# A change to a kernel

A Trainium2 kernel in raw Bass. Each change is traced through the code before it is run; then its result is given, and at the end why.

## The inputs

From the reference program:

~~~python
D_MODEL = 1024
BATCH = 1
SEQ = 1024
DEPTH = 1
DEC_BATCH = 8
DEC_SEQ = 16
PAST_LEN = 256
CHUNK = 64
HEAD_DIM = 64
D_MIX = D_MODEL
D_FOX = D_MIX // 4
H_FOX = D_FOX // HEAD_DIM
D_BAND = D_MIX // 4
H_BAND = D_BAND // HEAD_DIM
D_LRU = D_MIX // 2
LRU_BLOCKS = 8
LRU_BW = D_LRU // LRU_BLOCKS
LRU_CONV = 4
RGLRU_C = 8.0
BAND_PREV = 8
BAND_LEN = (BAND_PREV + 1) * CHUNK
BAND_KEEP = BAND_PREV * CHUNK
REL_CLIP = 128
N_REL = REL_CLIP + CHUNK
D_FF = 3 * D_MODEL
FFN_CONV = 3
FOX_QBLOCK = 128
RMS_EPS = 1e-6
NEG_INF = -1e30
ATTN_SCALE = HEAD_DIM ** -0.5
SPLIT_SIZES = (D_FOX, D_FOX, D_FOX, H_FOX, D_LRU, D_LRU, D_BAND, D_BAND, D_BAND)
N_IN = 3 * D_FOX + H_FOX + 2 * D_LRU + 3 * D_BAND
kernel_name = 'hybrid_streaming_encoder_step'
~~~

The reference program's inputs, by name, type and shape:

~~~text
x_prompt: float32 [1, 1024, 1024]
x_sample: float32 [8, 16, 1024]
cache_fox_k: float32 [1, 8, 256, 4, 64]
cache_fox_v: float32 [1, 8, 256, 4, 64]
cache_fox_logf: float32 [1, 8, 256, 4]
cache_band_k: float32 [1, 8, 256, 4, 64]
cache_band_v: float32 [1, 8, 256, 4, 64]
state_lru_h: float32 [1, 8, 512]
state_lru_conv: float32 [1, 8, 3, 512]
state_ffn_conv: float32 [1, 8, 2, 3072]
norm_g: float32 [1, 4, 1024]
w_in: float32 [1, 1024, 2564]
b_forget: float32 [1, 4]
lru_conv_w: float32 [1, 4, 512]
lru_conv_b: float32 [1, 512]
lru_wa: float32 [1, 8, 64, 64]
lru_ba: float32 [1, 512]
lru_wx: float32 [1, 8, 64, 64]
lru_bx: float32 [1, 512]
lru_lambda: float32 [1, 512]
rel_bias: float32 [1, 4, 192]
w_out: float32 [1, 1024, 1024]
w_up: float32 [1, 1024, 6144]
ffn_conv_w: float32 [1, 3, 3072]
ffn_conv_b: float32 [1, 3072]
w_down: float32 [1, 3072, 1024]
~~~

## The kernel

This version passes the check below. Parts that the changes do not touch are left out, as marked.

~~~python
from contextlib import ExitStack
import concourse.bass as bass
from concourse import mybir
F32 = mybir.dt.float32
F32R = mybir.dt.float32r
BF16 = mybir.dt.bfloat16
ALU = mybir.AluOpType
ACT = mybir.ActivationFunctionType
AX = mybir.AxisListType
P = 128
D = 1024
KD = D // P
SEQ = 1024
NPT = SEQ // P
NS, TS = 8, 16
T = SEQ + NS * TS
NT = T // P
CW = T // 3
PAST = 256
CHUNK, HD = 64, 64
H = 4
DH = H * HD
# ... lines 23 to 34 left out
START = 3e38
SK = PAST + TS
# ... lines 37 to 47 left out
UNITS = [("x", C_X), ("x", C_X + 256), ("y", C_Y), ("y", C_Y + 256), ("fk", C_FK), ("fv", C_FV),
# ... lines 49 to 52 left out
def projection_outputs():
    outs = []
    for u, (kind, _) in enumerate(UNITS):
        first = {"x": 2 * u, "y": 2 * (u - 2)}.get(kind, 0)
        outs += [(kind, u, first + c) for c in range(3 if kind in KV else 2)]
    for j, after in enumerate(GATES_AFTER):
        at = outs.index(after) + 1
# ... lines 60 to 62 left out
OUTS = projection_outputs()
NO = len(OUTS)
KV_OUTS = [n for n, out in enumerate(OUTS) if out[0] in KV]
# ... lines 66 to 78 stand in the diff
    first = max(0, step[2] - 4)
    return first, step[2] - first + 1
def stage_stores():
    lots = []
    for kind in KV:
# ... lines 84 to 100 left out
    return sum(len(STORES[q]) for q in range(s + 1) if q % 2 == slot)
# ... lines 102 to 105 left out
        self.eng, self.sem, self.base, self.n = eng, sem, 0, 0
# ... lines 107 to 110 left out
def encoder_step(nc, i, o):
    with ExitStack() as ctx:
        def sb(name, shape, dt=F32, stack=ctx):
            return stack.enter_context(nc.sbuf_tensor(name, shape, dt))
        def sem(name):
            return ctx.enter_context(nc.semaphore(name))
# ... lines 117 to 122 left out
        stat = sb("stat", [P, 320])
# ... lines 124 to 126 left out
        with ExitStack() as s:
            kt_f = sb("kt_f", [P, 2, T], F32, s)
            kt_b = sb("kt_b", [P, 2, T], F32, s)
# ... lines 130 to 141 left out
        with ExitStack() as s:
            w_hi = sb("w_hi", [P, 3, 2048], F32R, s)
            w_lo = sb("w_lo", [P, 3, 2048], F32R, s)
        with ExitStack() as s:
            cache_k = sb("cache_k", [P, NS, 2, DH], F32, s)
            cache_v = sb("cache_v", [P, NS, 2, DH], F32, s)
            kt_s = sb("kt_s", [P, NS, 2, PAST], F32, s)
# ... lines 149 to 162 left out
        mix = sb("mix", [P, KD, T])
# ... lines 164 to 173 left out
        with ExitStack() as s:
            probs = sb("probs", [P, 2, 1024], F32, s)
            probs_t = sb("probs_t", [P, 2, 1024], F32, s)
            k_rows = sb("k_rows", [P, NT, DH], F32, s)
# ... lines 178 to 183 stand in the diff
            wx_hi = sb("wx_hi", [P, 2048], F32R, s)
            wx_lo = sb("wx_lo", [P, 2048], F32R, s)
            x_res = sb("x_res", [P, D], F32, s)
            x1 = sb("x1", [P, D], F32, s)
            y2 = sb("y2", [P, D], F32, s)
        fa_rows = probs_t[0:H, :, :].rearrange("p a b -> p (a b)")[:, 0:T]
        cum_rows = probs[0:H, 0, 0:SEQ]
        one_rows = probs[0:H, 1, 0:SEQ]
        rel_rows = k_rows[:, 0:6, :].rearrange("p a b -> p (a b)").rearrange("p (h c) -> p h c", h=H)
        state_rows = probs_t[:, 1, 512:1024]
        PS = ctx.enter_context(nc.psum_tensor("PS", [P, 8, 512], F32))
        x1_dram = nc.dram_tensor("x1_scratch", [T, D], F32, kind="Internal").ap()
        cum_dram = nc.dram_tensor("cum_scratch", [H, SEQ], F32, kind="Internal").ap()
        rel_dram = nc.dram_tensor("rel_scratch", [P, H * 384], F32, kind="Internal")
        kv_dram = {k + "_scr": nc.dram_tensor(k + "_scratch", [T, DH], F32, kind="Internal").ap() for k in ("bk", "bv")}
        kv_out = {}
        for kind, name in (("fk", "fox_k"), ("fv", "fox_v"), ("bk", "band_k"), ("bv", "band_v")):
# ... lines 201 to 218 left out
        lru_hist = chan[:, 2, 0:96].rearrange("p (b k j) -> p b k j", k=LH, j=LT)
        ffn_const = chan[:, 1, 0:96]
        ffn_hist = chan[:, 3:6, :].rearrange("p s c -> p (s c)").rearrange("p (b k j) -> p b k j", k=FH, j=FT)
# ... lines 222 to 228 stand in the diff
        TMP = 88
        chan_loaded = sem("chan_loaded")
        chan_turned = sem("chan_turned")
# ... lines 232 to 247 left out
        w_lo_ready = sem("w_lo_ready")
# ... lines 249 to 271 left out
        cum_ready = sem("cum_ready")
        cum_stored = sem("cum_stored")
        cum_loaded = sem("cum_loaded")
        bf_loaded = sem("bf_loaded")
        clogf_loaded = sem("clogf_loaded")
        rel_loaded = sem("rel_loaded")
        rel_filled = sem("rel_filled")
        rel_stored = sem("rel_stored")
# ... lines 280 to 286 stand in the diff
        state_used = sem("state_used")
        rows_ready = sem("rows_ready")
        q_blocks_ready = sem("q_blocks_ready")
# ... lines 290 to 300 stand in the diff
        x1_ready = sem("x1_ready")
        x1_sq = sem("x1_sq")
        y2_ready = sem("y2_ready")
# ... lines 304 to 324 left out
        ffn_turned = sem("ffn_turned")
        ffn_rows_ready = sem("ffn_rows_ready")
        stored = sem("stored")
# ... lines 328 to 335 stand in the diff
            return PS[:, b0:b0 + 2, :].rearrange("p b (k c) -> p (b k) c", c=P)
        block = ctx.enter_context(nc.Block())
        @block.sync
        def _(sp):
            for t in range(3):
                sp.dma_start(x_in[:, t, :], rows_of(xp, xs, t)).then_inc(x_loaded[t], 16)
                if t == 0:
                    sp.dma_start(gains[:, 0, :], i["norm_g"][0, 0:1, :].to_broadcast([P, D]))\
                      .then_inc(gain_loaded, 16)
            def load_half(r, dst, src):
                if r >= 2:
                    sp.wait_ge(w_lo_ready, r - 1)
                sp.dma_start(dst, src).then_inc(raw_loaded[r % 2], 16)
            def load_in(r):
                c0 = UNITS[r // 2][1]
                k0 = 4 * (r % 2)
# ... lines 352 to 355 left out
            for t in range(3, NT):
                sp.wait_ge(y_ready, t - 2)
                sp.dma_start(x_in[:, t % 3, :], rows_of(xp, xs, t)).then_inc(x_loaded[t % 3], 16)
# ... lines 359 to 363 left out
            for q in range(8):
                r = R_OUT + q
                h, k0 = q // 4, 2 * (q % 4)
                load_half(r, raw[:, r % 2, :].rearrange("p (k c) -> p k c", k=2),
                          w_out[k0 * P:(k0 + 2) * P, h * 512:(h + 1) * 512].rearrange("(k p) c -> p k c", p=P))
            sp.wait_ge(y_ready, NT)
            for g in range(2):
                sp.dma_start(gains[:, g, :], i["norm_g"][0, 1 + g:2 + g, :].to_broadcast([P, D]))\
# ... lines 372 to 378 stand in the diff
            def load_group(g, r0):
                for c in range(FG):
                    for half in range(2):
                        r = 2 * c + half
                        sp.wait_ge(w_lo_ready, r0 + r - 1)
                        sp.dma_start(raw[:, r % 2, :].rearrange("p (k c) -> p k c", k=KD),
                                     w_up[:, bass.ds(g * (FG * P) + (half * DFF + c * P), P)]
                                     .rearrange("(k p) c -> p k c", p=P)).then_inc(raw_loaded[r % 2], 16)
                for k in range(FG):
                    sp.wait_ge(w_lo_ready, r0 + 4 + k - 1)
# ... lines 389 to 392 left out
            sp.wait_ge(y2_ready, NT)
            sp.dma_start(gains[:, 0, :], i["norm_g"][0, 3:4, :].to_broadcast([P, D])).then_inc(gain3_loaded, 16)
            sp.wait_ge(x1_stored, 16 * NT)
            sp.wait_ge(val_done, FT)
            sp.dma_start(x1_back[:, :, :], x1_dram.rearrange("(c p) d -> p c d", p=P)).then_inc(x1_loaded, 16)
            for t in range(NT):
                sp.wait_ge(y_final, t + 1)
                sp.dma_start(rows_of(yp, ys, t), f_acc[:, t, :]).then_inc(y_stored, 16)
            sp.wait_ge(y_stored, 16 * NT)
        @block.gpsimd
        def _(pool):
# ... lines 404 to 427 left out
            for k, name in enumerate(("lru_wa", "lru_wx")):
                src = i[name][0].rearrange("(j two) d e -> two d j e", two=2)
# ... lines 430 to 432 left out
            for s, lot in enumerate(STORES):
                pool.wait_ge(out_used, KV_OUTS[s] + 1)
                for name, t0, n, c in lot:
                    dst = kv_dram.get(name)
                    if dst is None:
                        dst = kv_out[name]
# ... lines 439 to 448 left out
            pool.dma_start(k_rows[:, 0:NPT, :], tile_rows(kv_out["fk_p"], 0, NPT)).then_inc(k_loaded, 16)
            pool.dma_start(k_rows[:, NPT:NT, :], tile_rows(kv_out["fk_s"], 0, 1)).then_inc(k_loaded, 16)
            pool.dma_start(v_f[:, 0:NPT, :], tile_rows(kv_out["fv_p"], 0, NPT)).then_inc(v_loaded, 16)
            pool.dma_start(v_f[:, NPT:NT, :], tile_rows(kv_out["fv_s"], 0, 1)).then_inc(v_loaded, 16)
# ... lines 453 to 455 left out
            pool.affine_select(out=upper[:, :], in_=upper[:, :], compare_op=ALU.is_ge, fill=0.0, base=0,
                               pattern=[[1, SK]], channel_multiplier=-1).then_inc(att_tables, 1)
# ... lines 458 to 463 left out
            future = logf_new[:, 0:2, :].rearrange("p a c -> p (a c)").rearrange("p (g c) -> p g c", g=NS)
            step(pool.memset(future, BIG))
            pool.affine_select(out=future, in_=future, compare_op=ALU.is_gt, fill=0.0, base=0,
# ... lines 467 to 479 stand in the diff
            pool.dma_start(o["fox_logf_s"].rearrange("l b s h -> (l b s) h"), logf[:, NPT, :]).then_inc(stored, 16)
            pool.wait_ge(cum_ready, 1)
            pool.dma_start(cum_dram, cum_rows).then_inc(cum_stored, 16)
            pool.wait_ge(cum_stored, 16)
            pool.dma_start(cum_b[:, :, :], cum_dram.rearrange("(a h) c -> a h c", a=1).to_broadcast([P, H, SEQ]))\
                .then_inc(cum_loaded, 16)
            pool.wait_ge(turned_used, N_TURN_K)
# ... lines 487 to 494 left out
            for b2 in range(2):
                for h in range(H):
                    src = bass.AP(rel_dram, 127 + h * 384, [[pitch - 1, TS], [1, P + TS]])
                    row = 64 * b2 + TS * h
                    pool.dma_start(band_bias_s[row:row + TS, P:SK], src).then_inc(rel_skewed, 16)
            pool.dma_start(k_rows[:, :, :], tile_rows(kv_dram["bk_scr"], 0, NT)).then_inc(k_loaded, 16)
            pool.dma_start(v_b[:, :, :], tile_rows(kv_dram["bv_scr"], 0, NT)).then_inc(v_loaded, 16)
            pool.wait_ge(rows_ready, 1)
            for name, r0, n in (("lru_h_p", 0, 1), ("lru_h_s", 1, NS)):
# ... lines 504 to 511 stand in the diff
            pool.wait_ge(x1_loaded, 16)
            for t in range(NT):
                pool.wait_ge(f_normed, t + 1)
                pool.tensor_tensor(f_acc[:, t, :], f_acc[:, t, :], x1_back[:, t, :], ALU.add).then_inc(y_final, 1)
# ... lines 516 to 520 left out
        def _(act):
            step = Chain(act, act_step)
            def norm_hi(t):
                act.wait_ge(x_turned, t + 1)
                act.activation(act_hi[:, :, t * P:(t + 1) * P], turned_x(t), ACT.Copy).then_inc(hi_ready, 1)
            def split_hi(r, dst):
                act.wait_ge(raw_loaded[r % 2], 16 * (r // 2 + 1))
                act.activation(dst, raw[:, r % 2, :], ACT.Copy).then_inc(w_hi_ready, 1)
            def split_unit_half(u, half):
                split_hi(2 * u + half, w_hi[:, u % 3, half * 1024:(half + 1) * 1024])
            for t in range(NT):
                act.wait_ge(x_loaded[t % 3], 16 * (t // 3 + 1))
                step(act.activation(square0[:, :], x_in[:, t % 3, :], ACT.Square,
                                    accum_out=stat[:, SS0 + t:SS0 + t + 1]))
                if t == 0:
                    act.wait_ge(eps_ready, 1)
                act.activation(stat[:, RM0 + t:RM0 + t + 1], stat[:, SS0 + t:SS0 + t + 1], ACT.Sqrt,
                               scale=1.0 / D, bias=stat[:, EPSC:EPSC + 1]).then_inc(rms_ready, 1)
# ... lines 539 to 553 left out
            for n, (kind, u, j) in enumerate(OUTS):
# ... lines 555 to 587 left out
                elif kind in KV:
# ... lines 589 to 591 left out
                    act.activation(stage[:, staged % 2, :, :], banks[:, :, 0:DH], ACT.Copy).then_inc(out_used, 1)
                    staged += 1
                elif kind in ("fq", "bq"):
                    act.wait_ge(conv_ready, LT)
                    act.wait_ge(out_done, n + 1)
                    act.activation(mix[:, (0 if kind == "fq" else 6) + j, :].rearrange("p (b c) -> p b c", b=3),
                                   banks[:, :, 0:CW], ACT.Copy, scale=QS).then_inc(out_used, 1)
# ... lines 599 to 611 left out
            act.activation(state_rows[0:36, :], PS[0:36, 7, :], ACT.Copy).then_inc(rows_ready, 1)
            def used_batch(q, dst, width):
                act.wait_ge(turned, q + 1)
                act.activation(dst, PS[:, q % 4, 0:width], ACT.Copy).then_inc(turned_used, 1)
            def key_batches(q0, kt):
                for q in range(N_TURN_K):
# ... lines 618 to 663 stand in the diff
                               PS[:, 4:6, :].rearrange("p b (k c) -> p (b k) c", c=P), ACT.Copy).then_inc(h2_hi, 1)
            for t in range(NT):
                s0 = 2 * (t % 2)
                act.wait_ge(mixed, t + 1)
                step(act.activation(PS[:, 6:8, :], PS[:, s0:s0 + 2, :], ACT.Square,
                                    accum_out=stat[:, SS1 + t:SS1 + t + 1]))
                act.activation(stat[:, SS1 + t:SS1 + t + 1], stat[:, SS1 + t:SS1 + t + 1], ACT.Sqrt, scale=1.0 / D,
                               bias=stat[:, EPSC:EPSC + 1]).then_inc(mix_sq, 1)
                act.wait_ge(x1_ready, t + 1)
                step(act.activation(PS[:, 6:8, :].rearrange("p b c -> p (b c)"), x1[:, :], ACT.Square,
                                    accum_out=stat[:, SS2 + t:SS2 + t + 1]))
                act.activation(stat[:, SS2 + t:SS2 + t + 1], stat[:, SS2 + t:SS2 + t + 1], ACT.Sqrt, scale=1.0 / D,
                               bias=stat[:, EPSC:EPSC + 1]).then_inc(x1_sq, 1)
# ... lines 677 to 683 left out
            act.wait_ge(mixed, NT)
# ... lines 685 to 720 left out
            for t in range(NT):
# ... lines 722 to 725 left out
                step(act.activation(square3[:, :], f_acc[:, t, :], ACT.Square,
                                    accum_out=stat[:, SS3 + t:SS3 + t + 1]))
                act.activation(stat[:, SS3 + t:SS3 + t + 1], stat[:, SS3 + t:SS3 + t + 1], ACT.Sqrt, scale=1.0 / D,
                               bias=stat[:, EPSC:EPSC + 1]).then_inc(f_sq, 1)
        @block.vector
        def _(dve):
# ... lines 732 to 746 left out
            def norm_lo(t):
                dve.wait_ge(hi_ready, t + 1)
                cols = slice(t * P, (t + 1) * P)
                subtract(act_lo[:, :, cols], turned_x(t), act_hi[:, :, cols]).then_inc(lo_ready, 1)
            def split_lo(r, hi, lo):
                dve.wait_ge(w_hi_ready, r + 1)
                subtract(lo, raw[:, r % 2, :], hi).then_inc(w_lo_ready, 1)
# ... lines 754 to 866 left out
            def spread_queries(tile0):
                for h in range(H):
                    t, rows = h // 2, slice(64 * (h % 2), 64 * (h % 2) + 64)
                    last = dve.tensor_copy(q_blocks[rows, :, t, TS * h:TS * (h + 1)],
                                           mix[rows, tile0 + t, SEQ:T].rearrange("p (b c) -> p b c", b=NS))
                last.then_inc(q_blocks_ready, 1)
# ... lines 873 to 878 left out
            def band_tables():
                dve.wait_ge(rel_skewed, 16 * (1 + 2 * H))
                step(dve.tensor_scalar(band_bias[:, :, BANDW - 256:], band_bias[:, :, BANDW - 256:], -1.0, None,
                                       ALU.mult))
# ... lines 883 to 885 left out
                dve.memset(band_bias[64:P, :, 0:CHUNK], BIG)
                step(dve.tensor_scalar(band_bias_s[:, P:SK], band_bias_s[:, P:SK], -1.0, None, ALU.mult))
# ... lines 888 to 893 stand in the diff
                    w, bias = SK, band_bias_s[:, :]
                elif st[0] == "pf":
                    w = P * key_blocks(st)[1]
                    bias = cum_b[:, st[1], 0:w]
# ... lines 898 to 930 stand in the diff
                        c0 = SEQ + 2 * TS * st[1]
                        last = dve.tensor_copy(
                            mix[rows, tile0 + t, c0:c0 + 2 * TS].rearrange("p (b c) -> p b c", b=2),
# ... lines 934 to 966 stand in the diff
                cols = slice(t * P, (t + 1) * P)
                dve.wait_ge(mix_sq, t + 1)
                inv = stat[:, SS1 + t:SS1 + t + 1]
                step(dve.reciprocal(inv, inv))
                if t >= 1:
                    dve.wait_ge(x1_stored, 16 * t)
                step(dve.scalar_tensor_tensor(x1[:, :], PS[:, s0:s0 + 2, :].rearrange("p b c -> p (b c)"), inv,
                                              gains[:, 0, :], ALU.mult, ALU.mult))
                dve.wait_ge(res_loaded, 16 * (t + 1))
                dve.tensor_tensor(x1[:, :], x1[:, :], x_res[:, :], ALU.add).then_inc(x1_ready, 1)
                dve.wait_ge(x1_sq, t + 1)
                inv = stat[:, SS2 + t:SS2 + t + 1]
# ... lines 979 to 985 left out
            dve.wait_ge(mixed, NT)
            for t in range(NT):
                for half in range(2):
                    dve.memset(f_acc[:, t, half * 512:(half + 1) * 512], 0.0).then_inc(added, 1)
            step(dve.memset(gate_pad[:, 0:FH], 0.0))
            def split_group_half(r, k):
                cols = slice((k % 2) * 1024, (k % 2 + 1) * 1024)
                dve.wait_ge(w_hi_ready, r + 1)
                subtract(w_lo[:, k // 2, cols], raw[:, k % 2, :], w_hi[:, k // 2, cols]).then_inc(w_lo_ready, 1)
# ... lines 995 to 1049 left out
            def finish(t):
                dve.wait_ge(f_sq, t + 1)
                inv = stat[:, SS3 + t:SS3 + t + 1]
# ... lines 1053 to 1063 left out
        def _(pe):
            bank_cols = lambda b, w: PS[:, b, 0:w]
            def turn(out, in_, rows=P):
                return pe.transpose(out, in_, ident[0:rows, 0:rows])
# ... lines 1068 to 1149 left out
            def key_batches(q0, need):
                pe.wait_ge(k_loaded, need)
                for q in range(q0, q0 + N_TURN_K):
                    ct, part = (q - q0) // 3, (q - q0) % 3
                    if q >= 4:
                        pe.wait_ge(turned_used, q - 3)
# ... lines 1156 to 1176 stand in the diff
                    k0, nk = key_blocks(st)
                    for b in range((nk + 3) // 4):
                        n_b = min(4, nk - 4 * b)
                        c0 = (k0 + 4 * b) * P
                        diag = st[0] == "pf" and b == (nk - 1) // 4
                        last = pe.matmul(PS[:, 2 * s + b, 0:n_b * P], mix[rows, tile, q * P:(q + 1) * P],
                                         kt[rows, t, c0:c0 + n_b * P], start=True, stop=not diag)
                        if diag:
                            last = pe.matmul(PS[:, 2 * s + b, (n_b - 1) * P:n_b * P], ident_b[:, :], cmask_b[:, :],
                                             start=False, stop=True)
                else:
                    kt = kt_f if st[0] == "sf" else kt_b
                    for b2 in range(2):
                        b = 2 * st[1] + b2
                        out = PS[64 * b2:64 * b2 + 64, 2 * s, :]
                        fox = st[0] == "sf"
                        for t in range(2):
                            last = pe.matmul(out[:, 0:PAST], q_blocks[:, b, t, :], kt_s[:, b, t, :],
                                             start=t == 0, stop=(t == 1 and not fox))
                        if fox:
                            pe.matmul(out[:, 0:PAST], logf_rows[:, 2 * b, :], upper[:, 0:PAST], start=False, stop=False)
                            last = pe.matmul(out[:, P:PAST], logf_rows[:, 2 * b + 1, :], upper[:, 0:P],
                                             start=False, stop=True)
                        c0 = SEQ + TS * b
                        for t in range(2):
                            last = pe.matmul(out[:, PAST:SK], q_blocks[:, b, t, :], kt[:, t, c0:c0 + TS],
                                             start=t == 0, stop=(t == 1 and not fox))
                        if fox:
                            pe.matmul(out[:, PAST:SK], logf_rows[:, 2 * b, :], upper[:, PAST:SK], start=False, stop=False)
                            pe.matmul(out[:, PAST:SK], logf_rows[:, 2 * b + 1, :], upper[:, P:P + TS],
                                      start=False, stop=False)
# ... lines 1208 to 1235 stand in the diff
                        for b2 in range(2):
                            b = 2 * st[1] + b2
                            out = PS[:, 6 + s, (2 * t + b2) * 64:(2 * t + b2 + 1) * 64]
                            for k in range(3):
                                vals = cache_v[:, b, k, t * P:(t + 1) * P] if k < 2 else v[:, NPT, t * P:(t + 1) * P]
# ... lines 1241 to 1274 stand in the diff
                    pe.wait_ge(h2_lo, t)
                for k in range(KD):
                    last = turn(PS[:, 4 + k // 4, (k % 4) * P:(k % 4 + 1) * P], y2[:, k * P:(k + 1) * P])
                last.then_inc(y2_turned, 1)
            def wout_tile(part, h, k):
# ... lines 1280 to 1292 stand in the diff
                                             wout_tile(wp, h, k), start=(m == 0 and k == 0),
                                             stop=(m == 2 and k == KD - 1))
                last.then_inc(mixed, 1)
# ... lines 1296 to 1299 left out
            def down(g, q, ks):
                t, cols = q // 2, slice((q % 2) * 512, (q % 2 + 1) * 512)
# ... lines 1302 to 1313 left out
            def ffn_group(g, is_last):
                for c in range(FG):
                    j = g * FG + c
                    for half in range(2):
                        pe.wait_ge(w_lo_ready, g * 6 + (R_FFN + 2 * c + half + 1))
                        if c == 0:
                            pe.wait_ge(added, g * 18 + (13, 16)[half])
                        else:
                            pe.wait_ge((gate_evac, f_ready)[half], j)
                        w = [x[:, c, half * 1024:(half + 1) * 1024].rearrange("p (k c) -> p k c", k=KD)
                             for x in (w_hi, w_lo)]
                        channels_out(3 * half, lambda part, k: w[part][:, k, :])\
                            .then_inc((gate_done, val_done)[half], 1)
# ... lines 1327 to 1379 left out
~~~

## The check

Each version is built for the chip and then run in the instruction-level simulator with its race detector on. The run must end, and the outputs must be finite and agree with the reference within bounds. A version can fail by a data race, a semaphore race, a deadlock, NaN or inf, wrong values, a read of memory that it has not written, or a refusal by the build. The simulator fills memory that was never written with NaN and refuses most reads of bytes that still belong to an earlier tile.

## Change 1, to the kernel above

~~~diff
--- before.py
+++ after.py
@@ -66,13 +66,26 @@
 def last_output(u):
     return max(n for n, o in enumerate(OUTS) if o[1] == u)
 def attention_steps():
-    steps = [("pf", h, i) for i in range(NPT) for h in range(H)]
-    steps += [("sf", p) for p in range(NS // 2)]
-    steps += [("pb", h, i) for i in range(NPT) for h in range(H)]
-    steps += [("sb", p) for p in range(NS // 2)]
-    return steps
+    fox = [("pf", h, i) for i in range(NPT) for h in range(H)]
+    band = [("pb", h, i) for i in range(NPT) for h in range(H)]
+    pairs = range(NS // 2)
+    def with_keys(steps):
+        n = len(steps) - 2 * len(pairs)
+        mixed = [x for p in pairs for x in (("kt", p), steps[n + 2 * p], steps[n + 2 * p + 1])]
+        return steps[:n] + mixed
+    return (with_keys(fox) + [("sf", p) for p in pairs] + with_keys(band[:16]) + [("sb", p) for p in pairs]
+            + band[16:])
 STEPS = attention_steps()
 NSTEP = len(STEPS)
+REAL = [n for n, st in enumerate(STEPS) if st[0] != "kt"]
+COUNT = {n: r for r, n in enumerate(REAL)}
+NREAL = len(REAL)
+SAMPLE = [n for n in REAL if STEPS[n][0][0] == "s"]
+KEY_TURNS = [n for n, st in enumerate(STEPS) if st[0] == "kt"]
+FIRST = {kind: min(n for n in REAL if STEPS[n][0] == kind) for kind in ("pf", "sf", "pb", "sb")}
+LAST = {kind: max(n for n in REAL if STEPS[n][0] == kind) for kind in ("pf", "sf", "pb", "sb")}
+PAIRS = [n for n in REAL if STEPS[n][0][0] == "p" and STEPS[n][1] % 2 == 1]
+OUT_SPLITS = [LAST["sb"] + 4 + 2 * q for q in range(6)]
 def key_blocks(step):
     if step[0] == "pf":
         return 0, step[2] + 1
@@ -178,6 +191,7 @@
             fox_mask_s = sb("fox_mask_s", [P, SK], F32, s)
             band_bias_s = sb("band_bias_s", [P, SK], F32, s)
             upper = sb("upper", [P, SK], F32, s)
+            out_rows = sb("out_rows", [P, 2, P], F32, s)
             logf = sb("logf", [P, NT, H], F32, s)
             cache_logf = sb("cache_logf", [P, 2 * NS, H], F32, s)
         with ExitStack() as s:
@@ -222,7 +236,7 @@
         SS0, RM0, RR0 = 0, 9, 18
         SP4 = 28
         EPSC = 32
-        RMIN, RSUM, RINV = 40, 42, 44
+        RMIN, RSUM, RINV = 34, 38, 44
         SS1, SS2, SS3 = 48, 57, 66
         BF_ = 76
         BLK = 80
@@ -280,7 +294,8 @@
         rel_skewed = sem("rel_skewed")
         k_loaded = sem("k_loaded")
         v_loaded = sem("v_loaded")
-        cache_loaded = sem("cache_loaded")
+        cache_k_loaded = sem("cache_k_loaded")
+        cache_v_loaded = sem("cache_v_loaded")
         turned = sem("turned")
         turned_used = sem("turned_used")
         state_turned = sem("state_turned")
@@ -290,11 +305,13 @@
         scores_ready = sem("scores_ready")
         scores_used = sem("scores_used")
         exp_ready = sem("exp_ready")
-        probs_ready = sem("probs_ready")
+        sample_probs_ready = sem("sample_probs_ready")
         probs_turned = sem("probs_turned")
         probs_t_ready = sem("probs_t_ready")
         att_out = sem("att_out")
         att_out_used = sem("att_out_used")
+        pair_turned = sem("pair_turned")
+        pair_used = sem("pair_used")
         res_loaded = sem("res_loaded")
         mixed = sem("mixed")
         mix_sq = sem("mix_sq")
@@ -328,8 +345,6 @@
         R_OUT = 2 * NU
         R_FFN = R_OUT + 8
         N_TURN_K = 6
-        SEGMENTS = [("pf", 2 * N_TURN_K), ("sf", NS), ("pb", 0), ("sb", NS)]
-        seg_steps = [[n for n, s_ in enumerate(STEPS) if s_[0] == kind] for kind, _ in SEGMENTS]
         FIRST_SPLITS = (2, 3)
         def turned_x(t):
             b0 = 6 - 2 * (t % 2)
@@ -372,7 +387,7 @@
                   .then_inc(gain2_loaded, 16)
             for t in range(NT):
                 if t == 0:
-                    sp.wait_ge(att_out_used, NSTEP)
+                    sp.wait_ge(pair_used, len(PAIRS))
                 else:
                     sp.wait_ge(x1_ready, t)
                 sp.dma_start(x_res[:, :], rows_of(xp, xs, t)).then_inc(res_loaded, 16)
@@ -467,13 +482,13 @@
                                pattern=[[TS, NS], [1, TS]], channel_multiplier=-1).then_inc(att_tables, 1)
             pool.dma_start(cache_logf[:, :, :].rearrange("p (b k) h -> p b k h", k=2),
                            i["cache_fox_logf"][0].rearrange("b (k p) h -> p b k h", p=P)).then_inc(clogf_loaded, 16)
-            def load_caches(k_name, v_name):
-                for dst, name in ((cache_k, k_name), (cache_v, v_name)):
-                    src = i[name][0].rearrange("b (k p) h d -> p b k (h d)", p=P)
-                    for half in range(2):
-                        pool.dma_start(dst[:, 4 * half:4 * half + 4, :, :], src[:, 4 * half:4 * half + 4])\
-                            .then_inc(cache_loaded, 16)
-            load_caches("cache_fox_k", "cache_fox_v")
+            def load_cache(dst, name, loaded):
+                src = i[name][0].rearrange("b (k p) h d -> p b k (h d)", p=P)
+                for half in range(2):
+                    pool.dma_start(dst[:, 4 * half:4 * half + 4, :, :], src[:, 4 * half:4 * half + 4])\
+                        .then_inc(loaded, 16)
+            load_cache(cache_k, "cache_fox_k", cache_k_loaded)
+            load_cache(cache_v, "cache_fox_v", cache_v_loaded)
             pool.wait_ge(logf_ready, 1)
             pool.dma_start(o["fox_logf_p"].rearrange("l b (c p) h -> p (l b c) h", p=P), logf[:, 0:NPT, :])\
                 .then_inc(stored, 16)
@@ -504,8 +519,10 @@
                 pool.dma_start(o[name].rearrange("l b c -> (l b) c"), state_rows[r0:r0 + n, :]).then_inc(stored, 16)
             for name, r0, n in (("lru_conv_p", 9, LH), ("lru_conv_s", 12, NS * LH)):
                 pool.dma_start(o[name].rearrange("l b k c -> (l b k) c"), state_rows[r0:r0 + n, :]).then_inc(stored, 16)
-            pool.wait_ge(att_out, seg_steps[1][-1] + 1)
-            load_caches("cache_band_k", "cache_band_v")
+            pool.wait_ge(scores_ready, KEY_TURNS[NS // 2 - 1] + 1)
+            load_cache(cache_k, "cache_band_k", cache_k_loaded)
+            pool.wait_ge(att_out, COUNT[LAST["sf"]] + 1)
+            load_cache(cache_v, "cache_band_v", cache_v_loaded)
             for t in range(NT):
                 pool.wait_ge(x1_ready, t + 1)
                 pool.dma_start(x1_dram[t * P:(t + 1) * P, :], x1[:, :]).then_inc(x1_stored, 16)
@@ -618,46 +635,44 @@
                     ct, part = q // 3, q % 3
                     n = 4 if part < 2 else 1
                     used_batch(q0 + q, kt[:, ct, part * 512:part * 512 + n * P], n * P)
-            def cache_batches(q0):
-                for b in range(NS):
-                    used_batch(q0 + b, kt_s[:, b, :, :].rearrange("p t c -> p (t c)"), 512)
             def widths(n):
                 st = STEPS[n]
                 return SK if st[0][0] == "s" else P * key_blocks(st)[1]
-            def turned_back(n):
-                act.wait_ge(probs_turned, n + 1)
-                if n >= 2:
-                    act.wait_ge(att_out, n - 1)
-                if n == 1:
+            def turned_back(r):
+                n = REAL[r]
+                act.wait_ge(probs_turned, r + 1)
+                if r >= 2:
+                    act.wait_ge(att_out, r - 1)
+                if r == 1:
                     act.wait_ge(stored, 16 * 6)
                 w = 3 * P if STEPS[n][0][0] == "s" else widths(n)
-                act.activation(probs_t[:, n % 2, 0:w], PS[:, 4:6, :].rearrange("p b c -> p (b c)")[:, 0:w], ACT.Copy)\
+                act.activation(probs_t[:, r % 2, 0:w], PS[:, 4:6, :].rearrange("p b c -> p (b c)")[:, 0:w], ACT.Copy)\
                    .then_inc(probs_t_ready, 1)
-            q0 = 0
-            for (kind, batches), steps in zip(SEGMENTS, seg_steps):
-                if kind == "pf":
-                    key_batches(0, kt_f)
-                    key_batches(N_TURN_K, kt_b)
-                elif batches:
-                    cache_batches(q0)
-                q0 += batches
-                for n in steps:
-                    act.wait_ge(scores_used, n + 1)
-                    act.activation(probs[:, n % 2, 0:widths(n)], probs[:, n % 2, 0:widths(n)], ACT.Exp, scale=-1.0,
-                                   bias=stat[:, RMIN + n % 2:RMIN + n % 2 + 1],
-                                   accum_out=stat[:, RSUM + n % 2:RSUM + n % 2 + 1]).then_inc(exp_ready, 1)
-                    if n > steps[0]:
-                        turned_back(n - 1)
-                turned_back(steps[-1])
-            for q in range(8):
-                dst = w_hi[:, q // 2, (q % 2) * 1024:(q % 2 + 1) * 1024] if q < 6 else \
-                    wx_hi[:, (q - 6) * 1024:(q - 5) * 1024]
+            def out_split(q):
                 if q == 0:
-                    act.wait_ge(att_out_used, NSTEP)
-                split_hi(R_OUT + q, dst)
+                    act.wait_ge(att_out, COUNT[LAST["sb"]] + 1)
+                split_hi(R_OUT + q, w_hi[:, q // 2, (q % 2) * 1024:(q % 2 + 1) * 1024])
+            key_batches(0, kt_f)
+            key_batches(N_TURN_K, kt_b)
+            for r, n in enumerate(REAL):
+                act.wait_ge(scores_used, n + 1)
+                if r >= 4:
+                    act.wait_ge(att_out_used, r - 3)
+                act.activation(probs[:, r % 2, 0:widths(n)], probs[:, r % 2, 0:widths(n)], ACT.Exp, scale=-1.0,
+                               bias=stat[:, RMIN + r % 2:RMIN + r % 2 + 1],
+                               accum_out=stat[:, RSUM + r % 4:RSUM + r % 4 + 1]).then_inc(exp_ready, 1)
+                if r >= 1:
+                    turned_back(r - 1)
+                if n in OUT_SPLITS:
+                    out_split(OUT_SPLITS.index(n))
+            turned_back(NREAL - 1)
+            act.wait_ge(pair_used, len(PAIRS))
             for t in range(NT):
                 act.activation(act_hi[:, :, t * P:(t + 1) * P], mix[:, :, t * P:(t + 1) * P], ACT.Copy)\
                    .then_inc(hi_ready, 1)
+                if t == 0:
+                    for q in (6, 7):
+                        split_hi(R_OUT + q, wx_hi[:, (q - 6) * 1024:(q - 5) * 1024])
             def h2_half(t):
                 act.wait_ge(y2_turned, t + 1)
                 act.activation(act_hi[:, :, t * P:(t + 1) * P],
@@ -888,6 +903,13 @@
                 step(dve.tensor_copy(band_bias_s[:, 0:P], band_bias_s[:, P:P + 1].to_broadcast([P, P])))
             def take_scores(n):
                 st, s = STEPS[n], n % 2
+                src = PS[:, 2 * s:2 * s + 2, :].rearrange("p b c -> p (b c)")
+                dve.wait_ge(scores_ready, n + 1)
+                if st[0] == "kt":
+                    dve.tensor_copy(kt_s[:, 2 * st[1]:2 * st[1] + 2, :, :].rearrange("p b t c -> p (b t c)"), src)\
+                        .then_inc(scores_used, 1)
+                    return
+                r = COUNT[n]
                 if st[0] == "sf":
                     w, bias = SK, fox_mask_s[:, :]
                 elif st[0] == "sb":
@@ -898,33 +920,31 @@
                 else:
                     w = P * key_blocks(st)[1]
                     bias = band_bias[:, st[1], BANDW - w:BANDW]
-                dve.wait_ge(scores_ready, n + 1)
-                if n >= 2:
-                    dve.wait_ge(probs_turned, n - 1)
-                src = PS[:, 2 * s:2 * s + 2, :].rearrange("p b c -> p (b c)")[:, 0:w]
-                dve.tensor_tensor_reduce(out=probs[:, s, 0:w], in0=src, in1=bias, scale=1.0, scalar=START,
-                                         op0=ALU.add, op1=ALU.min, accum_out=stat[:, RMIN + s:RMIN + s + 1])\
-                   .then_inc(scores_used, 1)
-            def normalise(n):
-                st, s = STEPS[n], n % 2
-                inv = stat[:, RINV + s:RINV + s + 1]
+                if r >= 2:
+                    dve.wait_ge(probs_turned, r - 1)
+                dve.tensor_tensor_reduce(out=probs[:, r % 2, 0:w], in0=src[:, 0:w], in1=bias, scale=1.0, scalar=START,
+                                         op0=ALU.add, op1=ALU.min,
+                                         accum_out=stat[:, RMIN + r % 2:RMIN + r % 2 + 1]).then_inc(scores_used, 1)
+            def invert_sum(r):
+                inv = stat[:, RINV + r % 2:RINV + r % 2 + 1]
+                dve.wait_ge(exp_ready, r + 1)
+                step(dve.reciprocal(inv, stat[:, RSUM + r % 4:RSUM + r % 4 + 1]))
+                return inv
+            def normalise_sample(r):
+                st, s = STEPS[REAL[r]], r % 2
+                step(dve.memset(probs[:, s, 512:512 + P], 0.0))
+                inv = invert_sum(r)
+                for b2 in range(2):
+                    rows, c0 = slice(64 * b2, 64 * b2 + 64), 512 + TS * (2 * st[1] + b2)
+                    dve.tensor_scalar(probs[rows, s, c0:c0 + TS], probs[rows, s, PAST:SK],
+                                      stat[rows, RINV + s:RINV + s + 1], None, ALU.mult)
+                dve.tensor_scalar(probs[:, s, 0:PAST], probs[:, s, 0:PAST], inv, None, ALU.mult)\
+                    .then_inc(sample_probs_ready, 1)
+            def take_output(r):
+                n = REAL[r]
+                st, bank = STEPS[n], 6 + r % 2
                 if st[0][0] == "s":
-                    step(dve.memset(probs[:, s, 512:512 + P], 0.0))
-                dve.wait_ge(exp_ready, n + 1)
-                step(dve.reciprocal(inv, stat[:, RSUM + s:RSUM + s + 1]))
-                if st[0][0] == "s":
-                    for b2 in range(2):
-                        rows, c0 = slice(64 * b2, 64 * b2 + 64), 512 + TS * (2 * st[1] + b2)
-                        dve.tensor_scalar(probs[rows, s, c0:c0 + TS], probs[rows, s, PAST:SK],
-                                          stat[rows, RINV + s:RINV + s + 1], None, ALU.mult)
-                    w = PAST
-                else:
-                    w = P * key_blocks(st)[1]
-                dve.tensor_scalar(probs[:, s, 0:w], probs[:, s, 0:w], inv, None, ALU.mult).then_inc(probs_ready, 1)
-            def take_output(n):
-                st, bank = STEPS[n], 6 + n % 2
-                dve.wait_ge(att_out, n + 1)
-                if st[0][0] == "s":
+                    dve.wait_ge(att_out, r + 1)
                     tile0 = 0 if st[0] == "sf" else 6
                     for h in range(H):
                         t, rows = h // 2, slice(64 * (h % 2), 64 * (h % 2) + 64)
@@ -934,33 +954,53 @@
                             PS[rows, bank, 128 * t:128 * t + 128].rearrange("p (b c) -> p b c", b=2)
                             [:, :, TS * h:TS * (h + 1)])
                     last.then_inc(att_out_used, 1)
-                else:
-                    h, q = st[1], st[2]
-                    rows = slice(64 * (h % 2), 64 * (h % 2) + 64)
-                    dve.tensor_copy(mix[rows, (0 if st[0] == "pf" else 6) + h // 2, q * P:(q + 1) * P],
-                                    PS[rows, bank, 0:P]).then_inc(att_out_used, 1)
-            for (kind, _), steps in zip(SEGMENTS, seg_steps):
-                if kind == "pf":
-                    dve.wait_ge(cum_loaded, 16)
-                if kind == "sf":
+                    return
+                inv = invert_sum(r)
+                h = st[1]
+                pair = PAIRS.index(n if h % 2 else REAL[r + 1])
+                if pair >= 2:
+                    dve.wait_ge(pair_turned, pair - 1)
+                dve.wait_ge(att_out, r + 1)
+                dve.tensor_scalar(out_rows[:, pair % 2, HD * (h % 2):HD * (h % 2 + 1)], PS[:, bank, 0:HD], inv, None,
+                                  ALU.mult).then_inc(att_out_used, 1)
+            def take_pair(r):
+                if REAL[r] in PAIRS:
+                    pair = PAIRS.index(REAL[r])
+                    kind, h, q = STEPS[REAL[r]]
+                    dve.wait_ge(pair_turned, pair + 1)
+                    dve.tensor_copy(mix[:, (0 if kind == "pf" else 6) + h // 2, q * P:(q + 1) * P],
+                                    PS[:, 6 + pair % 2, 256:256 + P]).then_inc(pair_used, 1)
+            dve.wait_ge(cum_loaded, 16)
+            for n in range(NSTEP):
+                take_scores(n)
+                if n in COUNT:
+                    r = COUNT[n]
+                    if r >= 2:
+                        take_output(r - 2)
+                    if r >= 3:
+                        take_pair(r - 3)
+                    if n in SAMPLE:
+                        normalise_sample(r)
+                if n == FIRST["sf"] - 14:
                     band_tables()
-                if kind == "sb":
+                if n == FIRST["pb"] + 2:
                     spread_queries(6)
-                for n in steps:
-                    take_scores(n)
-                    if n - 2 >= steps[0]:
-                        take_output(n - 2)
-                    normalise(n)
-                take_output(steps[-1] - 1)
-                take_output(steps[-1])
-            for q in range(8):
-                k, half = q // 2, slice((q % 2) * 1024, (q % 2 + 1) * 1024)
-                hi, lo = (w_hi[:, k, half], w_lo[:, k, half]) if q < 6 else (wx_hi[:, half], wx_lo[:, half])
-                split_lo(R_OUT + q, hi, lo)
+                if n in OUT_SPLITS:
+                    q = OUT_SPLITS.index(n)
+                    cols = slice((q % 2) * 1024, (q % 2 + 1) * 1024)
+                    split_lo(R_OUT + q, w_hi[:, q // 2, cols], w_lo[:, q // 2, cols])
+            take_output(NREAL - 2)
+            take_pair(NREAL - 3)
+            take_output(NREAL - 1)
+            take_pair(NREAL - 1)
             for t in range(NT):
                 cols = slice(t * P, (t + 1) * P)
                 dve.wait_ge(hi_ready, NT + t + 1)
                 subtract(act_lo[:, :, cols], mix[:, :, cols], act_hi[:, :, cols]).then_inc(lo_ready, 1)
+                if t == 0:
+                    for q in (6, 7):
+                        half = slice((q - 6) * 1024, (q - 5) * 1024)
+                        split_lo(R_OUT + q, wx_hi[:, half], wx_lo[:, half])
             dve.wait_ge(gain2_loaded, 32)
             for t in range(NT):
                 s0 = 2 * (t % 2)
@@ -1156,21 +1196,26 @@
                     for c in range(4 if part < 2 else 1):
                         last = turn(PS[:, q % 4, c * P:(c + 1) * P], k_rows[:, 4 * part + c, ct * P:(ct + 1) * P])
                     last.then_inc(turned, 1)
-            def cache_batches(q0, need):
-                pe.wait_ge(cache_loaded, need)
-                for b in range(NS):
-                    q = q0 + b
-                    pe.wait_ge(turned_used, q - 3)
-                    for t in range(2):
-                        for k in range(2):
-                            c = 2 * t + k
-                            last = turn(PS[:, q % 4, c * P:(c + 1) * P], cache_k[:, b, k, t * P:(t + 1) * P])
-                    last.then_inc(turned, 1)
             def scores(n):
                 st, s = STEPS[n], n % 2
                 if n >= 2:
                     pe.wait_ge(scores_used, n - 1)
-                if st[0][0] == "p":
+                if n == KEY_TURNS[0]:
+                    pe.wait_ge(cache_k_loaded, 32)
+                if n == KEY_TURNS[NS // 2]:
+                    pe.wait_ge(cache_k_loaded, 64)
+                if n == FIRST["sf"]:
+                    pe.wait_ge(q_blocks_ready, 1)
+                if n == FIRST["sb"]:
+                    pe.wait_ge(q_blocks_ready, 2)
+                if st[0] == "kt":
+                    for b2 in range(2):
+                        for t in range(2):
+                            for k in range(2):
+                                c0 = (2 * t + k) * P
+                                last = turn(PS[:, 2 * s + b2, c0:c0 + P],
+                                            cache_k[:, 2 * st[1] + b2, k, t * P:(t + 1) * P])
+                elif st[0][0] == "p":
                     h, q = st[1], st[2]
                     rows, t = slice(64 * (h % 2), 64 * (h % 2) + 64), h // 2
                     kt, tile = (kt_f, t) if st[0] == "pf" else (kt_b, 6 + t)
@@ -1208,28 +1253,38 @@
                             last = pe.matmul(out[:, PAST:SK], logf_new[:, b, :], upper[:, TS * b:TS * (b + 1)],
                                              start=False, stop=True)
                 last.then_inc(scores_ready, 1)
-            def turn_probs(n):
-                st, s = STEPS[n], n % 2
-                pe.wait_ge(probs_ready, n + 1)
-                if n >= 1:
-                    pe.wait_ge(probs_t_ready, n)
-                blocks = (0, P, 512) if st[0][0] == "s" else [P * b for b in range(key_blocks(st)[1])]
+            def turn_probs(r):
+                st, s = STEPS[REAL[r]], r % 2
+                if st[0][0] == "s":
+                    pe.wait_ge(sample_probs_ready, SAMPLE.index(REAL[r]) + 1)
+                    blocks = (0, P, 512)
+                else:
+                    pe.wait_ge(exp_ready, r + 1)
+                    blocks = [P * b for b in range(key_blocks(st)[1])]
+                if r >= 1:
+                    pe.wait_ge(probs_t_ready, r)
                 for b, c0 in enumerate(blocks):
                     last = turn(PS[:, 4 + b // 4, (b % 4) * P:(b % 4 + 1) * P], probs[:, s, c0:c0 + P])
                 last.then_inc(probs_turned, 1)
-            def values(n):
-                st, s = STEPS[n], n % 2
-                pe.wait_ge(probs_t_ready, n + 1)
-                if n >= 2:
-                    pe.wait_ge(att_out_used, n - 1)
+            def values(r):
+                n = REAL[r]
+                st, s = STEPS[n], r % 2
+                if n == FIRST["sf"]:
+                    pe.wait_ge(cache_v_loaded, 32)
+                if n == FIRST["pb"]:
+                    pe.wait_ge(v_loaded, 48)
+                if n == FIRST["sb"]:
+                    pe.wait_ge(cache_v_loaded, 64)
+                pe.wait_ge(probs_t_ready, r + 1)
+                if r >= 2:
+                    pe.wait_ge(att_out_used, r - 1)
                 if st[0][0] == "p":
                     h = st[1]
                     v = v_f if st[0] == "pf" else v_b
                     k0, nk = key_blocks(st)
                     for b in range(nk):
-                        last = pe.matmul(PS[64 * (h % 2):64 * (h % 2) + 64, 6 + s, 0:P],
-                                         v[:, k0 + b, HD * h:HD * (h + 1)], probs_t[:, s, b * P:(b + 1) * P],
-                                         start=b == 0, stop=b == nk - 1)
+                        last = pe.matmul(PS[:, 6 + s, 0:HD], probs_t[:, s, b * P:(b + 1) * P],
+                                         v[:, k0 + b, HD * h:HD * (h + 1)], start=b == 0, stop=b == nk - 1)
                 else:
                     v = v_f if st[0] == "sf" else v_b
                     for t in range(2):
@@ -1241,34 +1296,36 @@
                                 last = pe.matmul(out, vals, probs_t[:, s, k * P + 64 * b2:k * P + 64 * b2 + 64],
                                                  start=k == 0, stop=k == 2)
                 last.then_inc(att_out, 1)
+            def turn_pair(r):
+                if REAL[r] in PAIRS:
+                    pair = PAIRS.index(REAL[r])
+                    pe.wait_ge(att_out_used, r + 1)
+                    if pair >= 2:
+                        pe.wait_ge(pair_used, pair - 1)
+                    turn(PS[:, 6 + pair % 2, 256:256 + P], out_rows[:, pair % 2, :]).then_inc(pair_turned, 1)
             key_batches(0, 32)
             pe.wait_ge(logf_ready, 1)
             for t in range(NPT):
                 last = turn(PS[0:H, 4 + t // 4, (t % 4) * P:(t % 4 + 1) * P], logf[:, t, :])
             last.then_inc(logf_turned, 1)
             key_batches(N_TURN_K, 48)
-            q0 = 2 * N_TURN_K
-            for (kind, batches), steps in zip(SEGMENTS, seg_steps):
-                if kind == "pf":
-                    pe.wait_ge(cum_ready, 1)
-                    pe.wait_ge(v_loaded, 32)
-                    pe.wait_ge(rows_ready, 1)
-                elif batches:
-                    pe.wait_ge(scores_used, steps[0])
-                    cache_batches(q0, 64 if kind == "sf" else 128)
-                    q0 += batches
-                    pe.wait_ge(q_blocks_ready, 1 if kind == "sf" else 2)
-                else:
-                    pe.wait_ge(v_loaded, 48)
-                pe.wait_ge(turned_used, q0)
-                scores(steps[0])
-                for n in steps:
-                    if n < steps[-1]:
-                        scores(n + 1)
-                    if n > steps[0]:
-                        values(n - 1)
-                    turn_probs(n)
-                values(steps[-1])
+            pe.wait_ge(cum_ready, 1)
+            pe.wait_ge(v_loaded, 32)
+            pe.wait_ge(rows_ready, 1)
+            pe.wait_ge(turned_used, 2 * N_TURN_K)
+            scores(0)
+            for n in range(NSTEP):
+                if n + 1 < NSTEP:
+                    scores(n + 1)
+                if n in COUNT:
+                    r = COUNT[n]
+                    if r >= 1:
+                        values(r - 1)
+                    if r >= 2:
+                        turn_pair(r - 2)
+                    turn_probs(r)
+            values(NREAL - 1)
+            turn_pair(NREAL - 1)
             def turn_y2(t):
                 pe.wait_ge(y2_ready, t + 1)
                 if t >= 1:
@@ -1280,13 +1337,15 @@
                 q = 2 * h + k // 4
                 w = (w_hi, w_lo)[part][:, q, :] if q < 3 else (wx_hi, wx_lo)[part][:, :]
                 return w[:, (k % 4) * 512:(k % 4 + 1) * 512]
-            pe.wait_ge(att_out_used, NSTEP)
-            pe.wait_ge(w_lo_ready, R_OUT + 8)
+            pe.wait_ge(pair_used, len(PAIRS))
+            pe.wait_ge(w_lo_ready, R_OUT + 4)
             for t in range(NT):
                 pe.wait_ge(lo_ready, NT + t + 1)
                 if t >= 2:
                     pe.wait_ge(x1_ready, t - 1)
                 for h in range(2):
+                    if t == 0 and h == 1:
+                        pe.wait_ge(w_lo_ready, R_OUT + 8)
                     for m, (ap, wp) in enumerate(((0, 0), (0, 1), (1, 0))):
                         for k in range(KD):
                             last = pe.matmul(PS[:, 2 * (t % 2) + h, :], acts[ap][:, k, t * P:(t + 1) * P],
~~~

### Trace

1. The diff, in order.
- `attention_steps` gains "kt" steps, moves sb ahead of half of pb, and adds REAL, COUNT, PAIRS and OUT_SPLITS.
- `out_rows` [P,2,P] is added (1 KiB per partition).
- RMIN and RSUM move to stat 34 and 38. RSUM gets four slots.
- `cache_loaded` splits in two. `sample_probs_ready`, `pair_turned` and `pair_used` are new. SEGMENTS goes.
- SP: x_res waits on `pair_used`.
- Pool: the cache loads split, with new gates.
- ACT: one loop over REAL; six out-splits move inside attention and two after.
- DVE: "kt" copies PSUM to kt_s; the output is scaled into out_rows; `take_pair` copies to mix.
- PE: key turns use score banks 0-3, `values` swaps operands, and `turn_pair` writes banks 6-7, columns 256:384.

2. Step numbers. pf occupies 0-23, then kt at 24, 27, 30, 33 among pf up to 35. sf is 36-39, pb 40-47, and kt at 48, 51, 54, 57 with pb to 59. sb is 60-63 and pb 64-79. NSTEP is 80, NREAL 72, and there are 32 pairs. OUT_SPLITS is 67, 69, ..., 77, six entries, all pb. Real index r has the parity of h in every pf and pb run.

3. Stat columns. SP4 may hold 28-31 and EPSC is 32. RMIN takes 34-35, RSUM 38-41, RINV 44-45, and SS1 starts at 48. Exp r overwrites the RSUM slot of r-4 after `act.wait_ge(att_out_used, r - 3)`, so `take_output(r-4)`, or for a sample step the earlier `normalise_sample(r-4)`, has read it. RMIN slot r%2 is rewritten after `probs_turned >= r-1`, which follows exp r-2. No clash.

4. Key turns. Step 24 writes banks 0-1 at c0 = (2t+k)*128 per sample. DVE copies 1024 columns into two samples of kt_s, which is 2*2*256. Does sf read kt_s before it is written? `scores(36)` waits `scores_used >= 35`, so steps 0-34 are done, kt 33 included. `scores(60)` waits for 59, covering 57. The band overwrite at 48 waits `scores_ready >= 49`; PE matmuls complete in program order, so the sf reads are over. Closed.

5. Caches. The band K load waits `scores_ready >= 34`, after all four fox turns; the V load waits `att_out >= 36`, after r = 35. PE waits 32 then 64 on each semaphore. The second load is gated by work behind the first wait, so no other increment can meet it. Closed.

6. Early out-splits. w_hi and w_lo (24 KiB each) and cache_k, cache_v, kt_s (16 KiB each) stand in successive stacks, so they may overlap. The first split waits `att_out >= COUNT[63]+1 = 56`, after every sb value matmul and therefore every sb score. Raw slot reuse keeps its `w_lo_ready` wait. wx_hi and wx_lo, which may share probs and probs_t, are filled only after `pair_used >= 32`. PE takes R_OUT+4 for h=0 (quarters 0 and 1) and R_OUT+8 for h=1. These agree.

7. Values and layout. `probs_t` block as stationary gives out[query, d], and the inverse sum is per query row, so scaling with a [P,1] scalar is right. The pair holds two heads in 128 columns; its transpose gives rows 64*(h%2)+d, as mix needs. Every odd r reaches `turn_pair`: the loop covers 0-69, the tail 71. `take_pair` covers 0-68 in the loop, then 69 and 71. q_blocks for band are spread at n = 42, after sf scores and before 60.

8. Deadlock? At r = 10 PE does `values(9)`, then `turn_probs(10)`. `values(9)` needs turned_back(9), which follows exp 10, needing take_scores(10) and `att_out_used >= 7`. DVE has then passed `take_output(7)`, done in iteration 9, whose values(7) was issued in PE iteration 8. At r = 11 `turn_pair(9)` needs `take_output(9)`, done in DVE iteration 11, which depends only on values(9). The tail r = 71 resolves likewise. No cycle.

9. out_rows. Pair p reuses slot p%2 after `pair_turned >= p-1`, so pair p-2 was turned. RAW and WAR are covered.

10. Banks 6 and 7. Four accesses now share them: `values(r)` writes 6+r%2, `take_output(r)` reads 6+r%2, `turn_pair` writes 6+pair%2 and `take_pair` reads 6+pair%2. The two parities are independent. Is PE's turn ordered against DVE's next read?
- Pair 2 has r = 8, pf h = 0 of block 2, and r = 9. `turn_pair(9)` comes in PE iteration 11, after `values(10)`, and writes bank 6 in all partitions.
- It waits `att_out_used >= 10`, so `take_output(9)` on bank 7 is done.
- DVE iteration 12 runs `take_output(10)`, which reads bank 6, columns 0:64, all partitions. It waits `exp_ready >= 11`, `pair_turned >= 2` (pair 3, so pairs 0 and 1) and `att_out >= 11`.
- `att_out` 11 is incremented by `values(10)`, issued before `turn_pair(9)`. `pair_turned` 2 does not include pair 2. The earlier `take_scores(12)` waits `scores_ready >= 13`, from `scores(12)` at the head of PE iteration 11, and `probs_turned >= 11`, from iteration 10. None follows `turn_pair(9)`.
So the PE write and the DVE read of bank 6 are unordered, in different columns. The Trainium skill, on PSUM, says two engines on the same bank and quadrant collide even at disjoint columns.

11. The other pairing. For odd pair 3, r = 10 and 11: `take_pair(11)` in DVE iteration 14 reads bank 7. PE iteration 14 runs `values(13)`, writing bank 7, after `att_out_used >= 12` and `probs_t_ready >= 14`. The latter needs exp 13 and so take_scores(13) of DVE iteration 13, plus turned_back(13), which follows exp 14 and take_scores(14). DVE does take_scores(14) before `take_pair(11)`, so nothing holds the PE write until the copy has finished. This is again an unordered same-bank pair.

12. Weighing. Bytes, counts, aliases and queue order hold up. What remains is bank 6/7 sharing between `turn_pair` or `take_pair` and the value outputs, with no edge between PE and DVE. A test by overlap alone could miss them; a test by ordering and bank catches it in the first pairs. The forecast is a data race in the form of a PSUM bank conflict, with a moderate possibility of passing.

Verdict before the run: it fails with a data race (chance of passing: 42 in 100).

### Result

The version failed with a data race.

~~~text
PsumBankConflict: PSUM bank conflict (core 0): DVE READ(PS) and the earlier PE WRITE(PS) both use PSUM bank 6, partitions 0-31, and nothing orders them: the earlier instruction is PE instruction #1976 and engine DVE is only synchronized with PE instructions through #1975.
Prior Instruction I-5123 :  PE Matmult wait:S[att_out_used]>=2 out=[dt.float32@PS_set+3328:[[4096, 128], [1, 128]]] in=[dt.float32@ident_set:[[128, 128], [1, 128]], dt.float32@out_rows_set:[[256, 128], [1, 128]]] start_tensor_calc=True stop_tensor_calc=True is_transpose=True tile_size=(128, 128) tile_position=(0, 0)  update:S[pair_turned]++1
Current Instruction I-1712 : DVE TensorScalarPtr wait:S[att_out]>=3 out=[dt.float32@out_rows_set+128:[[256, 128], [1, 64]]] in=[dt.float32@PS_set+3072:[[4096, 128], [1, 64]], dt.float32@stat_set+44:[[320, 128], [1, 1]]] op0=AluOpType.mult reverse0=False op1=AluOpType.bypass reverse1=False apply_transpose=False is_tensor_scalar_addr=False is_scalar_tensor_tensor=False is_tensor_tensor_scan=False negate_second_output=False  update:S[att_out_used]++1
~~~

## Trying a fix

Steps 10 and 11 found this. `turn_pair(1)` writes bank 6 (PS offset 3328, `att_out_used` 2); `take_output(2)` reads it at offset 3072 after `att_out` 3. Turns belong in bank 7, already drained by `take_output(r)`; odd `values` must then await `pair_used`, curing both pairings.

~~~diff
--- before.py
+++ after.py
@@ -970,5 +970,5 @@
                     dve.wait_ge(pair_turned, pair + 1)
                     dve.tensor_copy(mix[:, (0 if kind == "pf" else 6) + h // 2, q * P:(q + 1) * P],
-                                    PS[:, 6 + pair % 2, 256:256 + P]).then_inc(pair_used, 1)
+                                    PS[:, 7, 256:256 + P]).then_inc(pair_used, 1)
             dve.wait_ge(cum_loaded, 16)
             for n in range(NSTEP):
@@ -1279,4 +1279,6 @@
                 if r >= 2:
                     pe.wait_ge(att_out_used, r - 1)
+                if r % 2 and r >= 3:
+                    pe.wait_ge(pair_used, sum(COUNT[m] < r - 1 for m in PAIRS))
                 if st[0][0] == "p":
                     h = st[1]
@@ -1303,5 +1305,5 @@
                     if pair >= 2:
                         pe.wait_ge(pair_used, pair - 1)
-                    turn(PS[:, 6 + pair % 2, 256:256 + P], out_rows[:, pair % 2, :]).then_inc(pair_turned, 1)
+                    turn(PS[:, 7, 256:256 + P], out_rows[:, pair % 2, :]).then_inc(pair_turned, 1)
             key_batches(0, 32)
             pe.wait_ge(logf_ready, 1)
~~~

Every pair has an odd r, so its turn follows `take_output(r)` in bank 7, and the next DVE read there waits on `values(r+2)`, queued later. The new wait holds `values(r+2)` until `take_pair(r)`, whose inputs come from PE iterations up to r+2, so no cycle arises; the tail at r = 71 waits for 31 pairs. Bank 6 keeps only even outputs. A fault hidden in left-out lines or aliased memory remains the risk. Chance of passing: 85 in 100.

The patched version passed the check.

The run passed. It confirms that bank 7 with the new `pair_used` wait suffices, not either hunk alone; nothing ran on a chip. It cures the fault, giving up the alternating transpose bank and any overlap of odd `values` with pending pair copies. "the next DVE read there waits on `values(r+2)`" is false: `take_pair(r)` comes first and waits on `pair_turned`. The old `pair_used` wait in `turn_pair` is now redundant.

## Why change 1 failed

The rule is bank by quadrant, whatever the columns: the Trainium skill's PSUM page states it and the message applies it. Before the change `values` and `take_output` alone used banks 6 and 7 in attention, ordered both ways by `att_out` and `att_out_used`. On a chip the fault can do harm: the page says that overlapping accesses raise `PSUM_COLLISION` and colliding readers mostly get wrong data. How often they would overlap was not run.

The trace in hindsight. Step 10 decided it, with the right mechanism.

Its pair numbers are wrong. "Pair 2 has r = 8" is false: r = 8 and 9 form pair 4. "`pair_turned >= 2` (pair 3, so pairs 0 and 1)" is false: r = 10 belongs to pair 5, and the wait is for 4, pairs 0 to 3. Pair 4 is still left out, so the race stands; the reported case is pair 0.

Step 11's "odd pair 3, r = 10 and 11" is pair 5. Its second race, `values(13)` against `take_pair(11)` in bank 7, follows from the code but was not reported in the failing run. The patched version closes it: `values(13)` waits for `pair_used` >= 6.

Step 8's "which depends only on values(9)" is false: `take_output(9)` also waits for `exp_ready` >= 10 and, as part of pair 4, for `pair_turned` >= 3. Both are met by earlier work, so its finding of no cycle stands.

To carry over. When a change adds accesses to PSUM banks already in use, check every two accesses by different engines to one bank and quadrant for an edge that orders them, even when the columns are disjoint. Check both directions: a read after the other engine's latest write, as in step 10, and a write after the other engine's pending read, as in step 11.
